# A change to a kernel

A Trainium2 kernel in raw Bass. Each change is traced through the code before it is run; then its result is given, and at the end why.

## The inputs

From the reference program:

~~~python
D_MODEL = 1024
BATCH = 1
SEQ = 1024
DEPTH = 2
GRID_W = 64
Q_BLOCK = 128
HEAD_DIM = 64
N_HEADS_A = 8
N_KV_A = 2
N_HEADS_B = 4
MLA_Q_RANK = 192
MLA_KV_RANK = 128
MLA_NOPE = 64
MLA_ROPE = 32
MLA_V = 64
N_HEADS_C = 4
DIFF_QK = 32
DIFF_V = 64
D_FF = 2816
CONV_W = 3
ROPE_BASE = 10000.0
EPS = 1e-6
A_WIDTH = N_HEADS_A * HEAD_DIM + 2 * N_KV_A * HEAD_DIM
B_WIDTH = MLA_Q_RANK + MLA_KV_RANK + MLA_ROPE
C_WIDTH = 2 * N_HEADS_C * 2 * DIFF_QK + N_HEADS_C * DIFF_V
IN_WIDTH = A_WIDTH + B_WIDTH + C_WIDTH
MIX_WIDTH = N_HEADS_A * HEAD_DIM + N_HEADS_B * MLA_V + N_HEADS_C * DIFF_V
kernel_name = 'hybrid_parallel_heads_encoder'
_drawn_inputs = setup_inputs
def setup_inputs(seed: int = 0) -> dict:
    key = jax.random.key(seed)
    ks = jax.random.split(key, 21)
    def nrm(k, shape, scale):
        return scale * jax.random.normal(k, shape, jnp.float32)
    def gain(k, shape):
        return 1.0 + 0.02 * jax.random.normal(k, shape, jnp.float32)
    L = DEPTH
    return dict(
        x=jax.random.normal(ks[0], (BATCH, SEQ, D_MODEL), jnp.float32),
        norm_attn=gain(ks[1], (L, D_MODEL)),
        w_in=nrm(ks[2], (L, D_MODEL, IN_WIDTH), D_MODEL ** -0.5),
        q_norm_a=gain(ks[3], (L, HEAD_DIM)),
        k_norm_a=gain(ks[4], (L, HEAD_DIM)),
        q_a_norm_b=gain(ks[5], (L, MLA_Q_RANK)),
        w_uq_b=nrm(ks[6], (L, MLA_Q_RANK, N_HEADS_B * (MLA_NOPE + MLA_ROPE)), MLA_Q_RANK ** -0.5),
        kv_a_norm_b=gain(ks[7], (L, MLA_KV_RANK)),
        w_ukv_b=nrm(ks[8], (L, MLA_KV_RANK, N_HEADS_B * (MLA_NOPE + MLA_V)), MLA_KV_RANK ** -0.5),
        lambda_q1_c=nrm(ks[9], (L, DIFF_QK), 0.1),
        lambda_k1_c=nrm(ks[10], (L, DIFF_QK), 0.1),
        lambda_q2_c=nrm(ks[11], (L, DIFF_QK), 0.1),
        lambda_k2_c=nrm(ks[12], (L, DIFF_QK), 0.1),
        subln_c=gain(ks[13], (L, DIFF_V)),
        w_out=nrm(ks[14], (L, MIX_WIDTH, D_MODEL), MIX_WIDTH ** -0.5),
        norm_ffn=gain(ks[15], (L, D_MODEL)),
        w_up=nrm(ks[16], (L, D_MODEL, 2 * D_FF), D_MODEL ** -0.5),
        conv_w=nrm(ks[17], (L, CONV_W, 2 * D_FF), CONV_W ** -0.5),
        conv_b=nrm(ks[18], (L, 2 * D_FF), 0.01),
        w_down=nrm(ks[19], (L, D_FF, D_MODEL), D_FF ** -0.5),
        final_norm=gain(ks[20], (D_MODEL,)),
    )
def setup_inputs(seed=0):
    import zlib
    import numpy as np
    out = dict(_drawn_inputs(seed))
    spreads = {}
    factors = {'norm_attn': 2.745,
     'q_norm_a': 8.0,
     'k_norm_a': 8.0,
     'q_a_norm_b': 8.0,
     'kv_a_norm_b': 8.0,
     'lambda_q1_c': 4.842,
     'lambda_k1_c': 8.0,
     'subln_c': 5.061,
     'norm_ffn': 2.681,
     'conv_b': 5.476,
     'final_norm': 2.952}
    for name, (base, spread) in spreads.items():
        noise = np.random.default_rng([zlib.crc32(name.encode()), seed]).standard_normal(out[name].shape)
        drawn = base * np.exp(spread * noise) if base else spread * noise
        out[name] = __import__('jax').numpy.asarray(drawn.astype(out[name].dtype))
    for name, factor in factors.items():
        out[name] = (out[name] * factor).astype(out[name].dtype)
    return out
~~~

## The kernel

This version passes the check below. Parts that the changes do not touch are left out, as marked.

~~~python
from contextlib import ExitStack
import numpy as np
import concourse.bass as bass
from concourse import mybir
F32 = mybir.dt.float32
F32R = mybir.dt.float32r
F16 = mybir.dt.float16
ALU = mybir.AluOpType
ACT = mybir.ActivationFunctionType
AX = mybir.AxisListType
P = 128
L, T, D = 2, 1024, 1024
KT = D // P
TT = T // P
HALF = 512
# ... lines 16 to 20 left out
FT = FF // P
# ... lines 22 to 55 left out
V_CONV = V_LAM + 4 * CQK
V_LI = V_CONV + 4 * 2 * FT
VW = V_LI + 2
C_ID, C_ONE, C_BLK, C_SC, C_EPS = 0, P, 2 * P, 3 * P, 3 * P + 4
# ... lines 60 to 88 left out
def build(nc, x_in, first_gain, w_in, w_uq, w_ukv, w_out, w_up, w_down, vecs, consts, dist, rope_a, rope_b, out):
# ... lines 90 to 95 left out
    v_d, vc_d = dram("v_d", (2, T, (NKV + NB) * HD)), dram("vc_d", (T, NC * HD))
    x_d = dram("x_d", (KT, P, T))
    ctx = ExitStack()
    with ctx:
        def sb(stack, name, shape, dt=F32):
            return stack.enter_context(nc.sbuf_tensor(name, shape, dt))
# ... lines 102 to 107 stand in the diff
        ident, ones, blk = cst[:, C_ID:C_ID + P], cst[:, C_ONE:C_ONE + P], cst[:, C_BLK:C_BLK + P]
        eps = cst[:, C_EPS:C_EPS + 1]
        ph13 = ExitStack()
        xT, rstd = sb(ph13, "xT", [P, KT, T]), sb(ph13, "rstd", [P, T])
        ph1 = ExitStack()
        ra, rb_ = sb(ph1, "ra", [P, 2, T]), sb(ph1, "rb_", [P, 2, T])
        z, sq, r = sb(ph1, "z", [P, 2, T]), sb(ph1, "sq", [P, T]), sb(ph1, "r", [P, T])
        e = sb(ph1, "e", [P, 2, T])
        rg = sb(ph1, "rg", [P, 4, T], F32R)
        ch, cl = sb(ph1, "ch", [P, 3, T], F32R), sb(ph1, "cl", [P, 3, T], F32R)
        wqh, wql = sb(ph1, "wqh", [P, 2, 384], F32R), sb(ph1, "wql", [P, 2, 384], F32R)
        wkh, wkl = sb(ph1, "wkh", [P, 512], F32R), sb(ph1, "wkl", [P, 512], F32R)
        ph1.close()
        ph3 = ExitStack()
        w1h, w1l = sb(ph3, "w1h", [P, 2 * KT * P], F32R), sb(ph3, "w1l", [P, 2 * KT * P], F32R)
        draw = sb(ph3, "draw", [P, 2, D])
        dnh, dnl = sb(ph3, "dnh", [P, 2, D], F32R), sb(ph3, "dnl", [P, 2, D], F32R)
        ah, al = sb(ph3, "ah", [P, QUAD, T], F32R), sb(ph3, "al", [P, QUAD, T], F32R)
        u, cv = sb(ph3, "u", [P, 2, T + 2]), sb(ph3, "cv", [P, 2, T])
        sq3 = sb(ph3, "sq3", [P, T])
# ... lines 128 to 130 left out
        xr = sb(ring_stack, "xr", [P, 2 * (SLOTS - 2), T], F32R)
        ring_stack.close()
        ckv, swap = xT[:, KT - 1, :], xT[:, KT - 2, :]
        ph2 = ExitStack()
        stack = [[sb(ph2, f"stack{p}{s}", [P, T], F32R) for s in range(4)] for p in range(2)]
        nrm, osum = sb(ph2, "nrm", [P, HALF]), sb(ph2, "osum", [P, HALF])
        pth, ptl = sb(ph2, "pth", [P, NPT, HALF], F32R), sb(ph2, "ptl", [P, NPT, HALF], F32R)
        prob1a = sb(ph2, "prob1a", [P, 2, T])
        vst1 = sb(ph2, "vst1", [P, TT, P], F32R)
        dtab = sb(ph2, "dtab", [P, DW + P], F16)
        ptf = sb(ph2, "ptf", [P, NPT, HALF])
        vfull0 = sb(ph2, "vfull0", [P, TT, P])
        prob1b = sb(ph2, "prob1b", [P, 2, T])
        vfull = [vfull0, sb(ph2, "vfull1", [P, TT, P])]
        prob = sb(ph2, "prob", [P, 2, 4, T])
        vst = [sb(ph2, "vst0", [P, TT, P], F32R), vst1]
        nmx = sb(ph2, "nmx", [P, 2, 8])
        dinv = sb(ph2, "dinv", [P, 4])
        croot, cinv = sb(ph2, "croot", [P, 4 * TT]), sb(ph2, "cinv", [P, 4 * TT])
        rsum, rinv = sb(ph2, "rsum", [P, 2, 8]), sb(ph2, "rinv", [P, 2, 8])
        ph2.close()
        ps = ctx.enter_context(nc.psum_tensor("ps", [P, 8, HALF], F32))
        def sem(name):
# ... lines 154 to 162 stand in the diff
        sq_ready, sq_free, job_ready, job_free = sem("sq_ready"), sem("sq_free"), sem("job_ready"), sem("job_free")
        r_free, latent_ready, out_ready = sem("r_free"), sem("latent_ready"), sem("out_ready")
        roped, split_hi, split_lo, ring_stored = sem("roped"), sem("split_hi"), sem("split_lo"), [sem(f"ring_stored{i}") for i in range(SLOTS)]
        x_stored, rope_loaded = sem("x_stored"), sem("rope_loaded")
        stack_full, v_full = [sem("stack_full0"), sem("stack_full1")], [sem("v_full0"), sem("v_full1")]
        dtab_loaded = sem("dtab_loaded")
        scores_done, max_done, exp_done, mixed = sem("scores_done"), sem("max_done"), sem("exp_done"), sem("mixed")
        trans_done, pt_hi, pt_lo, av_done = sem("trans_done"), sem("pt_hi"), sem("pt_lo"), sem("av_done")
        ratio_done, map_scaled, mixed_first, dinv_done, norm_done, norm_copied, part_copied, o_read, o_ready, mix_hi, mix_lo = (
            sem(n) for n in ("ratio_done", "map_scaled", "mixed_first", "dinv_done", "norm_done", "norm_copied", "part_copied", "o_read", "o_ready", "mix_hi", "mix_lo"))
        lam_exp = sem("lam_exp")
        up_full, up_hi, up_lo, dn_full, dn_hi, dn_lo = (sem(n) for n in ("up_full", "up_hi", "up_lo", "dn_full", "dn_hi", "dn_lo"))
        out_full = [sem("out_full0"), sem("out_full1")]
        x_back = [sem(f"x_back{t}") for t in range(KT)]
        c_summed, c_squared, c_stat, c_root, c_inverted, c_repeated, c_spread, c_normed, c_hi, c_lo = (
            sem(n) for n in ("c_summed", "c_squared", "c_stat", "c_root", "c_inverted", "c_repeated", "c_spread", "c_normed", "c_hi", "c_lo"))
        op_done, stat_done, root_done, rstd_done = sem("op_done"), sem("stat_done"), sem("root_done"), sem("rstd_done")
        up_done, u_ready, tap_mid, conv_done, silu_done, prod_done, a_hi, a_lo = (
            sem(n) for n in ("up_done", "u_ready", "tap_mid", "conv_done", "silu_done", "prod_done", "a_hi", "a_lo"))
        down_done, y_done = sem("down_done"), sem("y_done")
        fin_ready, fin_trans, fin_copied, out_stored = sem("fin_ready"), sem("fin_trans"), sem("fin_copied"), [sem(f"out_stored{i}") for i in range(4)]
        def settle(eng):
            eng.sem_inc(settled[eng.engine.name], 1)
# ... lines 186 to 223 left out
        READY = [x for x in JOB_LIST if x[0] not in ("scq", "sckv", "sa")]
        NR = len(READY)
        def ready_no(kind, a):
            return READY.index((kind, a))
        def item_no(t):
            return ITEMS.index(t)
        stage = [z[:, 0, :], z[:, 1, :], e[:, 0, :], e[:, 1, :], ra[:, 0, :], ra[:, 1, :], rb_[:, 0, :], rb_[:, 1, :]]
        def out_slot(t):
# ... lines 232 to 237 stand in the diff
        LOADED0, VALUES0 = {}, {}
        for hh in range(0, NB + NC + NA, 2):
            g = HEADS[hh][0]
            LOADED0.setdefault(g, LOADED[0])
            VALUES0.setdefault(g, VALUES[0])
# ... lines 243 to 300 left out
        def mix_at(t_, x):
            p0, c0 = HD * x["par"], x["half"] * HALF
            return t_[p0:p0 + HD, bass.ds(x["tile"], 1), c0:c0 + HALF].rearrange("p a n -> p (a n)")
        block = ctx.enter_context(nc.Block())
        @block.sync
        def _(sp):
# ... lines 307 to 313 stand in the diff
                    sp.wait_ge(w_lo, l * NI + n - 1)
                    settle(sp)
                it, w, full = ITEMS[n], wslot(wraw, n % 2), wraw_full[n % 2]
                if it == "uq":
                    sp.dma_start(w[:, 0:384], w_uq[bass.ds(row, 1), 0:P, :].rearrange("a p n -> p (a n)")).then_inc(full, 16)
                    sp.dma_start(w[0:QR - P, 384:768], w_uq[bass.ds(row, 1), P:QR, :].rearrange("a p n -> p (a n)")).then_inc(full, 16)
                elif it == "ukv":
# ... lines 321 to 323 left out
            for n in range(4):
                raw_load(0, n, wait=n >= 2)
            meet(sp, 0, 0)
            for l in range(L):
                sp.dma_start(vec[:, :], vecs[bass.ds(l, 1), :, :].rearrange("a p n -> p (a n)")).then_inc(vec_loaded, 16)
# ... lines 329 to 331 left out
                sp.dma_start(x_d.rearrange("k p t -> p k t"), xT[:, :, :]).then_inc(x_stored, 16)
                def store_event(kind, a):
                    n = event_no(kind, a)
                    stored = ring_stored[SLOT_OF[n]]
                    if (kind, a) in WHOLE:
                        sp.wait_ge(job_free, l * len(FREED) + free_no(kind, a))
                        i = [t for t in range(NT) if TILES[t][0] == "vc"].index(a)
                        sp.dma_start(vc_d.rearrange("(m p) c -> p m c", p=P)[:, :, i * P:(i + 1) * P],
                                     ring(kind, a, 0).bitcast(F32).rearrange("p (m c) -> p m c", m=TT)).then_inc(stored, 16)
                        return
                    for s, ready in enumerate((split_hi, split_lo)):
                        sp.wait_ge(ready, l * len(SPLITS) + split_no(kind, a))
                        src = ring(kind, a, s).bitcast(F32)
                        if kind in ("tr", "tv"):
                            c0 = 0 if kind == "tv" else (1 + a) * P
                            sp.dma_start(v_d[s].rearrange("(m p) c -> p m c", p=P)[:, :, c0:c0 + P],
                                         src.rearrange("p (m c) -> p m c", m=TT)).then_inc(stored, 16)
                        elif kind == "uq":
                            dst = qr_d[s] if a == 0 else qn_d[s, (a - 1) * P:a * P, :]
                            sp.dma_start(dst, src).then_inc(stored, 16)
                        elif kind == "ukv":
                            sp.dma_start(kn_d[s, a * P:(a + 1) * P, :], src).then_inc(stored, 16)
                        elif kind == "kr":
                            sp.dma_start(kr_d[s], src[KR0:KR1, :]).then_inc(stored, 16)
                        else:
# ... lines 357 to 359 left out
                            sp.dma_start(dst[s, i * P:(i + 1) * P, :], src).then_inc(stored, 16)
# ... lines 361 to 448 left out
                for t in range(KT):
                    sp.dma_start(xT[:, t, :], x_d[t]).then_inc(x_back[t], 16)
# ... lines 451 to 464 left out
                for n in range(4):
                    raw_load(l + 1, n, wait=n >= 2, row=(l + 1) % L)
                meet(sp, l, 1)
                settle(sp)
            for t in range(KT):
                sp.wait_ge(fin_copied, t + 1)
                sp.dma_start(out.rearrange("(m p) d -> p m d", p=P)[:, :, t * P:(t + 1) * P],
                             out_slot(t).rearrange("p (m d) -> p m d", m=TT)).then_inc(out_stored[t % 4], 16)
# ... lines 473 to 475 left out
        def _(pool):
            def add_squares(n0, s0, sq_bufs):
                for t in range(1, KT):
                    pool.wait_ge(x_squared, n0 + t + 1)
                    if t > 1:
                        pool.wait_ge(sq_added, s0 + t - 1)
                    pool.tensor_tensor(rstd[:, :], rstd[:, :], sq_bufs[t % len(sq_bufs)], ALU.add).then_inc(sq_added, 1)
            def lo_item(l, n):
                it, w = ITEMS[n], wslot(wraw, n % 2)
                pool.wait_ge(w_hi, l * NI + n + 1)
                if it == "uq":
                    pool.tensor_tensor(wql[:, 0, :], w[:, 0:384], wqh[:, 0, :].bitcast(F32), ALU.subtract)
                    pool.tensor_tensor(wql[0:64, 1, :], w[0:64, 384:768], wqh[0:64, 1, :].bitcast(F32), ALU.subtract).then_inc(w_lo, 1)
                elif it == "ukv":
                    pool.tensor_tensor(wkl[:, :], w[:, 0:512], wkh[:, :].bitcast(F32), ALU.subtract).then_inc(w_lo, 1)
                else:
# ... lines 492 to 498 stand in the diff
                    lo_item(l, n)
                def scale_output(x):
                    rows = slice(HD * x["par"], HD * x["par"] + HD)
                    if x["group"] == "C":
                        return
                    pool.wait_ge(o_read, l * NAB + x["ab"] + 1 + O_CREDIT)
                    pool.wait_ge(norm_copied, l * NU + x["u"] + 1 + N_CREDIT)
                    pool.tensor_tensor(osum[rows, :], osum[rows, :], nrm[rows, :], ALU.mult).then_inc(o_ready, 1)
                    pool.wait_ge(o_ready, l * NU + x["u"] + 1 + O_CREDIT)
                def lo_mix(x):
                    rows = slice(HD * x["par"], HD * x["par"] + HD)
                    pool.wait_ge(mix_hi, l * NU + x["u"] + 1)
                    pool.tensor_tensor(mix_at(xgl, x), osum[rows, :], mix_at(xgh, x).bitcast(F32), ALU.subtract).then_inc(mix_lo, 1)
                    pool.wait_ge(mix_lo, l * NU + x["u"] + 1 + MIX_CREDIT)
                def mix_maps(x, q):
# ... lines 514 to 516 left out
                    pool.tensor_scalar(second_map(q), second_map(q), rinv[:, b, 2 * q + 1:2 * q + 2], None, ALU.mult).then_inc(map_scaled, 1)
# ... lines 518 to 520 left out
                def sum_c():
                    for c in range(2):
                        pool.tensor_tensor(prob1a[:, c, :], xgh[:, 6 + c, :].bitcast(F32), xgl[:, 6 + c, :].bitcast(F32), ALU.add).then_inc(c_summed, 1)
# ... lines 524 to 536 left out
                def lo_out(t):
                    pool.wait_ge(up_hi, l * (KT + FT) + t + 1)
                    pool.tensor_tensor(wslot(w0l, t % 2), wslot(wraw, t % 2), wslot(w0h, t % 2).bitcast(F32), ALU.subtract).then_inc(up_lo, 1)
# ... lines 540 to 547 left out
                def lo_up(f, par):
                    pool.wait_ge(up_hi, l * (KT + FT) + KT + f + 1)
                    pool.tensor_tensor(up_weights(par)[1][:, :], wraw[:, :], up_weights(par)[0][:, :].bitcast(F32), ALU.subtract).then_inc(up_lo, 1)
                def lo_down(g):
                    pool.wait_ge(dn_hi, l * GROUPS + g + 1)
                    pool.tensor_tensor(dnl[:, :, :], draw[:, :, :], dnh[:, :, :].bitcast(F32), ALU.subtract).then_inc(dn_lo, 1)
                def add_square(t):
                    pool.wait_ge(x_squared, l * 16 + 8 + t + 1)
                    if t > 1:
                        pool.wait_ge(sq_added, l * 14 + 7 + t - 1)
                    pool.tensor_tensor(rstd[:, :], rstd[:, :], sq3[:, :], ALU.add).then_inc(sq_added, 1)
# ... lines 559 to 569 left out
                add_squares(l * 16 + 16, l * 14 + 14, [cv[:, 0, :], cv[:, 1, :]])
                meet(pool, l, 1)
        @block.scalar
        def _(act):
            def gained(t, gain, final):
                act.wait_ge(*final)
                act.activation(xgh[:, t, :], xT[:, t, :], ACT.Identity, scale=gain[:, t:t + 1]).then_inc(xg_hi, 1)
            def square(t, final, s0, *bufs):
                act.wait_ge(*final)
                if t > len(bufs):
                    act.wait_ge(sq_added, s0 + t - len(bufs))
                act.activation(rstd[:, :] if t == 0 else bufs[t % len(bufs)], xT[:, t, :], ACT.Square).then_inc(x_squared, 1)
            def hi_item(l, n, wait=True):
                it, w = ITEMS[n], wslot(wraw, n % 2)
                act.wait_ge(wraw_full[n % 2], (l * RAWS[n % 2] + raw_dmas(n)) * 16)
                if it == "uq":
                    act.activation(wqh[:, 0, :], w[:, 0:384], ACT.Copy)
                    act.activation(wqh[0:64, 1, :], w[0:64, 384:768], ACT.Copy).then_inc(w_hi, 1)
                elif it == "ukv":
                    act.activation(wkh[:, :], w[:, 0:512], ACT.Copy).then_inc(w_hi, 1)
                else:
# ... lines 591 to 602 stand in the diff
                    act.activation(two(dst), ps[:, 4 + 2 * (j % 2):6 + 2 * (j % 2), :], ACT.Sqrt, bias=bias, scale=scale).then_inc(job_free, 1)
                def ring_free(kind, a):
                    n = event_no(kind, a)
                    before = [m for m in range(n) if SLOT_OF[m] == SLOT_OF[n]]
                    if before:
                        act.wait_ge(ring_stored[SLOT_OF[n]], (l * RINGS[SLOT_OF[n]] + ring_dmas(before[-1])) * 16)
                    elif SLOT_OF[n] >= 2:
                        act.wait_ge(x_stored, l * 16 + 16)
                def hi_event(kind, a):
                    rows = slice(0, P)
                    if kind == "uq":
                        act.wait_ge(roped, l + 1)
                        src = e[:, 0, :]
                    elif kind == "kr":
                        act.wait_ge(out_ready, l * len(OUTS) + out_no(a))
                        src, rows = e[:, 1, :], slice(KR0, KR1)
                    else:
                        src = z[:, a % 2, :]
# ... lines 621 to 625 left out
                    act.activation(ring(kind, a, 0)[rows, :], src[rows, :], ACT.Copy).then_inc(split_hi, 1)
                def job(kind, a):
                    j = job_no(kind, a)
                    if kind in ("scq", "sckv", "sa"):
                        act.wait_ge(sq_free, l * len(SQUARED) + {"scq": 2, "sckv": 3}.get(kind) if kind != "sa" else l * len(SQUARED) + SQUARED.index(a) + 1)
# ... lines 631 to 637 stand in the diff
                            act.wait_ge(latent_ready, l * 2 + 1)
                        elif kind == "sa" and a == A_TILES[0]:
                            act.wait_ge(latent_ready, l * 2 + 2)
                        elif kind == "sa":
                            act.wait_ge(out_ready, l * len(OUTS) + out_no(a) - 1)
                        if kind == "sa" and TILES[a][0] == "aq":
                            root(j, r[:, :], 1.0, cst[:, C_EPS + 1:C_EPS + 2])
                            return
                        root(j, r[:, :], {"sx": 1.0 / D, "scq": 1.0 / QR, "sckv": 1.0 / KVR, "sa": 1.0 / HD}[kind])
                    elif kind == "uq" and a == 0:
                        act.activation(two(e[:, 0, :]), src, ACT.Copy, scale=SCALE_B).then_inc(job_free, 1)
                    elif kind == "uq":
                        ring_free(kind, a)
                        act.activation(two(ring(kind, a, 0)), src, ACT.Copy, scale=SCALE_B).then_inc(split_hi, 1)
                    elif kind == "ukv" and a < 2:
                        ring_free(kind, a)
                        act.activation(two(ring(kind, a, 0)), src, ACT.Copy).then_inc(split_hi, 1)
                    elif kind == "ukv":
                        act.wait_ge(split_lo, l * len(SPLITS) + (split_no("uq", 0) if a == 3 else split_no("kr", 1)))
                        act.activation(two(e[:, 3 - a, :]), src, ACT.Copy).then_inc(job_free, 1)
                    else:
                        ring_free(kind, a)
                        s4 = src.rearrange("p b (m c) -> p (b m) c", m=4)
                        dst = ring(kind, a, 0).rearrange("p (m c) -> p m c", m=TT)
                        if (kind, a) in WHOLE:
                            act.activation(dst.bitcast(F32), s4, ACT.Copy).then_inc(job_free, 1)
                        else:
                            act.activation(dst, s4, ACT.Copy).then_inc(split_hi, 1)
                def exp_item(x, i):
                    it, b = x["item0"] + i, x["half"]
                    act.wait_ge(max_done, l * NS + it + 1)
                    if x["group"] == "C":
# ... lines 670 to 678 left out
                        scale = -1.0
                    else:
                        dst, scale = prob[:, b, i, :], 1.0
                    act.activation(two(dst), score_banks(i), ACT.Exp, bias=nmx[:, b, i:i + 1],
                                   scale=scale, accum_out=rsum[:, b, i:i + 1]).then_inc(exp_done, 1)
                nxt = 2
                for t in range(NT):
# ... lines 686 to 704 left out
                    if t in SQUARED:
# ... lines 706 to 709 left out
                        act.activation(sq[0:rows, :], (ckv if t == 2 else z[:, t % 2, :])[0:rows, :], ACT.Square).then_inc(sq_ready, 1)
                    if t - 1 in A_TILES:
                        hi_event("z", t - 1)
                def copy_norm(x):
                    act.wait_ge(norm_done, l * NU + x["u"] + 1)
                    act.wait_ge(o_ready, l * NU + x["u"] + O_CREDIT)
                    act.activation(nrm[:, :], ps[:, 7 - x["half"], :], ACT.Copy).then_inc(norm_copied, 1)
                def copy_part(x):
# ... lines 718 to 722 left out
                    act.activation(osum[there, :], ps[here, 6 + x["half"], :], ACT.Copy).then_inc(part_copied, 1)
                def hi_mix(x):
                    act.wait_ge(o_ready, l * NU + x["u"] + 1 + O_CREDIT)
                    rows = slice(HD * x["par"], HD * x["par"] + HD)
                    act.activation(mix_at(xgh, x), osum[rows, :], ACT.Copy).then_inc(mix_hi, 1)
                def act_unit(x, prev, nx, after):
                    for s in range(8):
# ... lines 730 to 737 left out
                        act.activation((ptf if x["group"] == "C" else pth)[:, s % NPT, :], ps[:, 4 + s % 2, :], ACT.Copy).then_inc(pt_hi, 1)
# ... lines 739 to 746 left out
                        if x["k"] == NU - 1 and s < 2:
                            act.wait_ge(c_summed, l * 2 + s + 1)
                            act.activation(prob1b[:, s, :], prob1a[:, s, :], ACT.Square).then_inc(c_squared, 1)
                        if x["k"] == NU - 1 and s == 5:
                            act.wait_ge(c_stat, l * 2 + 2)
                            act.activation(croot[:, :], ps[:, 2, 0:4 * TT], ACT.Sqrt, bias=eps, scale=1.0 / HD).then_inc(c_root, 1)
                        if x["k"] == NU - 1 and s >= 6:
                            c = s - 6
                            act.wait_ge(c_inverted, l + 1)
                            act.activation(crep[c].rearrange("p (m n) -> p m n", n=HD), cinv[:, 2 * TT * c:2 * TT * (c + 1)].unsqueeze(2).to_broadcast([P, 2 * TT, HD]),
                                           ACT.Copy).then_inc(c_repeated, 1)
                def hi_out(t):
# ... lines 759 to 763 left out
                    act.activation(wslot(w0h, t % 2), wslot(wraw, t % 2), ACT.Copy).then_inc(up_hi, 1)
# ... lines 765 to 769 left out
                for c in range(2):
                    act.wait_ge(c_normed, l * 2 + c + 1)
                    act.activation(xgh[:, 6 + c, :], prob1b[:, c, :], ACT.Copy).then_inc(c_hi, 1)
                hi_mix(last)
                def hi_up(f, par):
# ... lines 775 to 779 left out
                    act.activation(up_weights(par)[0][:, :], wraw[:, :], ACT.Copy).then_inc(up_hi, 1)
                def hi_down(g):
# ... lines 782 to 786 left out
                    act.activation(down_weights(g)[0], draw[:, :, :], ACT.Copy).then_inc(dn_hi, 1)
# ... lines 788 to 792 left out
                act.wait_ge(vec_loaded, l * 16 + 16)
# ... lines 794 to 799 left out
                act.activation(two(sq3[:, :]), ps[:, 4:6, :], ACT.Sqrt, bias=eps, scale=1.0 / D).then_inc(root_done, 1)
                hi_down(0)
                def mid_tap(f, c):
# ... lines 803 to 805 left out
                    act.activation(cv[:, c, :], u[:, c, 1:T + 1], ACT.Identity,
                                   scale=vec[:, bass.ds(f + (V_CONV + 2 * FT + c * FT), 1)],
                                   bias=vec[:, bass.ds(f + (V_CONV + 6 * FT + c * FT), 1)]).then_inc(tap_mid, 1)
# ... lines 809 to 811 left out
                def hi_a(m, q):
# ... lines 813 to 815 left out
                    act.activation(ah[:, q, :], cv[:, 0, :], ACT.Copy).then_inc(a_hi, 1)
# ... lines 817 to 830 left out
                for n in range(2):
                    hi_item(l + 1, n, wait=False)
                for t in range(KT):
                    final = (y_done, (l + 1) * (16 * GROUPS) - 16 + 2 * t + 2)
                    gained(t, vec[:, V_NEXT:V_NEXT + KT], final)
                    square(t, final, l * 14 + 14, cv[:, 0, :], cv[:, 1, :])
                meet(act, l, 1)
            act.wait_ge(stat_done, L + 1)
            act.activation(r[:, 0:TT], ps[:, 4, 0:TT], ACT.Sqrt, bias=eps, scale=1.0 / D).then_inc(root_done, 1)
            for t in range(KT):
                if t >= 2:
                    act.wait_ge(fin_trans, t - 1)
                act.activation(z[:, t % 2, :], xT[:, t, :], ACT.Identity, scale=vec[:, V_NEXT + t:V_NEXT + t + 1]).then_inc(fin_ready, 1)
        @block.vector
        def _(dve):
            step = Steps(dve, dve_step)
            for s, n in ((pt_lo, PT_CREDIT), (exp_done, EXP_CREDIT), (av_done, AV_CREDIT), (o_read, O_CREDIT), (o_ready, O_CREDIT), (norm_copied, N_CREDIT), (mix_lo, MIX_CREDIT)):
                for c in range(n):
                    dve.memset(small[64:65, 6:7], 0.0).then_inc(s, 1)
                    dve.wait_ge(s, c + 1)
            def lo_gained(t, n, gain):
                dve.wait_ge(xg_hi, n)
                dve.scalar_tensor_tensor(xgl[:, t, :], xT[:, t, :], gain[:, t:t + 1], xgh[:, t, :].bitcast(F32),
# ... lines 854 to 864 stand in the diff
                    dve.wait_ge(proj_done, l * NT + t + 1)
                    zz = ckv if t == 2 else z[:, t % 2, :]
                    if t == 2:
                        dve.wait_ge(x_stored, l * 16 + 16)
                    if ("z", t - 2) in SPLITS:
                        dve.wait_ge(split_lo, l * len(SPLITS) + split_no("z", t - 2))
                    if t == 14:
                        dve.wait_ge(job_ready, l * NR + ready_no("tv", 12) + 1)
                    if t == 1:
                        dve.tensor_tensor(two(z[0:CQ1, 1, :]), ps[0:CQ1, 2:4, :], two(rstd[0:CQ1, :]), ALU.mult)
                        dve.tensor_tensor(two(e[KR0:KR1, 1, :]), ps[KR0:KR1, 2:4, :], two(rstd[KR0:KR1, :]), ALU.mult).then_inc(z_ready, 1)
                        dve.wait_ge(z_ready, l * NT + t + 1)
                        return
                    for b in range(2):
                        src, dst, rs = ps[:, 2 * (t % 2) + b, :], zz[:, b * HALF:(b + 1) * HALF], rstd[:, b * HALF:(b + 1) * HALF]
                        if TILES[t][0] == "cq_":
                            i = C_TILES.index(t) // 2
                            ins = dve.scalar_tensor_tensor(dst, src, cst[:, C_SC + i:C_SC + i + 1], rs, ALU.mult, ALU.mult)
                        else:
                            ins = dve.tensor_tensor(dst, src, rs, ALU.mult)
                    ins.then_inc(z_ready, 1)
                    dve.wait_ge(z_ready, l * NT + t + 1)
                def rope(v, tab, r0, r1, shift, other):
# ... lines 888 to 890 left out
                    step(dve.tensor_tensor(other[r0:r1, :], other[r0:r1, :], tab[r0:r1, 1, :], ALU.mult))
                    step(dve.tensor_tensor(v[r0:r1, :], v[r0:r1, :], tab[r0:r1, 0, :], ALU.mult))
# ... lines 893 to 898 left out
                def wait_root(kind, a=0):
                    dve.wait_ge(job_free, l * len(FREED) + free_no(kind, a))
                def lo_event(kind, a):
                    dve.wait_ge(split_hi, l * len(SPLITS) + split_no(kind, a))
                    hi, lo = ring(kind, a, 0), ring(kind, a, 1)
                    src = None
                    if (kind, a) in JOB_LIST:
                        j = job_no(kind, a)
                        src = ps[:, 4 + 2 * (j % 2):6 + 2 * (j % 2), :]
                    if kind == "uq" and a:
                        ins = dve.scalar_tensor_tensor(two(lo), src, SCALE_B, two(hi.bitcast(F32)), ALU.mult, ALU.subtract)
                    elif kind == "ukv":
                        ins = dve.tensor_tensor(two(lo), src, two(hi.bitcast(F32)), ALU.subtract)
                    elif kind in ("tr", "tv"):
                        ins = dve.tensor_tensor(lo.rearrange("p (m c) -> p m c", m=TT), src.rearrange("p b (m c) -> p (b m) c", m=4),
                                                hi.bitcast(F32).rearrange("p (m c) -> p m c", m=TT), ALU.subtract)
                    else:
                        rows = slice(KR0, KR1) if kind == "kr" else slice(0, P)
                        src = {"uq": e[:, 0, :], "kr": e[:, 1, :]}.get(kind, z[:, a % 2, :])
                        ins = dve.tensor_tensor(lo[rows, :], src[rows, :], hi[rows, :].bitcast(F32), ALU.subtract)
                    ins.then_inc(split_lo, 1)
                def per_head(t):
                    wait_root("sa", t)
                    zz = z[:, t % 2, :]
                    g = V_QG if TILES[t][0] == "aq" else V_KG
                    step(dve.reciprocal(r[:, :], r[:, :]))
                    step(dve.scalar_tensor_tensor(zz, zz, vec[:, g:g + 1], r[:, :], ALU.mult, ALU.mult))
                    rope(zz, ra, 0, P, 16, r).then_inc(out_ready, 1)
                    dve.wait_ge(out_ready, l * len(OUTS) + out_no(t))
                def max_item(x, i):
                    b = x["half"]
                    dve.wait_ge(scores_done, l * NS + x["item0"] + i + 1)
                    src = score_banks(i)
                    if x["group"] == "C":
                        if x["u"] == U_C and i == 0:
                            dve.wait_ge(dtab_loaded, l * 16 + 16)
                        off = T - P - P * (4 * b + i // 2)
                        settle(dve)
                        dve.tensor_tensor_reduce(src, src, two(dtab[:, off:off + T]), SLOPES[x["h"]], 3.0e38, ALU.add, ALU.min,
                                                 nmx[:, b, i:i + 1]).then_inc(max_done, 1)
# ... lines 939 to 945 stand in the diff
                dve.wait_ge(vec_loaded, l * 16 + 16)
                for i in range(2):
                    a, b = V_LAM + 2 * i * CQK, V_LAM + (2 * i + 1) * CQK
                    step(dve.tensor_tensor(vec[:, a:a + CQK], vec[:, a:a + CQK], vec[:, b:b + CQK], ALU.mult))
                    step(dve.tensor_reduce(small[:, i:i + 1], vec[:, a:a + CQK], AX.X, ALU.add))
                step(dve.tensor_tensor(small[:, 5:6], vec[:, V_SUB:V_SUB + 1], vec[:, V_LI + 1:V_LI + 2], ALU.mult))
                evacuate(2)
                wait_root("scq")
                step(dve.reciprocal(r[:, :], r[:, :]))
# ... lines 955 to 958 left out
                wait_root("sckv")
                step(dve.reciprocal(r[:, :], r[:, :]))
# ... lines 961 to 969 left out
                dve.wait_ge(job_free, l * len(FREED) + free_no("uq", 0))
# ... lines 971 to 987 left out
                def mix_maps(x, i):
# ... lines 989 to 997 left out
                    dve.scalar_tensor_tensor(prob[:, b, i, :], second_map(i), rinv[:, b, c], prob[:, b, i, :],
                                             ALU.mult, ALU.add).then_inc(mixed, 1)
                def reciprocal_sums(x):
# ... lines 1001 to 1005 left out
                    dve.reciprocal(dinv[:, 0:4], sums).then_inc(dinv_done, 1)
                def sum_output(x):
                    rows, there = slice(HD * x["par"], HD * x["par"] + HD), part_rows(x)[1]
                    if x["group"] == "C":
# ... lines 1010 to 1012 left out
                        dve.tensor_tensor(osum[rows, :], ps[rows, 6 + x["half"], :], nrm[rows, :], ALU.mult).then_inc(o_ready, 1)
# ... lines 1014 to 1016 left out
                def dve_unit(x, prev, nx, after):
                    for s in range(8):
# ... lines 1019 to 1027 left out
                        if x["group"] != "C":
                            dve.wait_ge(pt_hi, l * (8 * NU) + x["u"] * 8 + s + 1)
                            dve.tensor_tensor(ptl[:, s % NPT, :], ps[:, 4 + s % 2, :], pth[:, s % NPT, :].bitcast(F32), ALU.subtract).then_inc(pt_lo, 1)
# ... lines 1031 to 1034 left out
                        if x["k"] == NU - 1 and s == 5:
                            dve.wait_ge(c_root, l + 1)
                            dve.reciprocal(cinv[:, :], croot[:, :]).then_inc(c_inverted, 1)
                def scale_c(c):
                    dve.wait_ge(c_spread, l * 2 + c + 1)
                    dve.scalar_tensor_tensor(two(prob1b[:, c, :]), two(prob1a[:, c, :]), small[:, 5:6], ps[:, 2 * c:2 * c + 2, :],
                                             ALU.mult, ALU.mult).then_inc(c_normed, 1)
                def lo_c(c):
                    dve.wait_ge(c_hi, l * 2 + c + 1)
                    dve.tensor_tensor(xgl[:, 6 + c, :], prob1b[:, c, :], xgh[:, 6 + c, :].bitcast(F32), ALU.subtract).then_inc(c_lo, 1)
# ... lines 1045 to 1054 left out
                for t in range(KT):
                    dve.wait_ge(op_done, l * KT + t + 1)
                    dve.wait_ge(x_back[t], l * 16 + 16)
                    dve.tensor_tensor(two(xT[:, t, :]), ps[:, 2 * (t % 2):2 * (t % 2) + 2, :], two(xT[:, t, :]), ALU.add).then_inc(x_final, 1)
# ... lines 1059 to 1061 left out
                dve.reciprocal(rstd[:, :], sq3[:, :]).then_inc(rstd_done, 1)
# ... lines 1063 to 1081 left out
                def gate_value(f):
                    dve.wait_ge(silu_done, l * FT + f + 1)
                    dve.tensor_tensor(cv[:, 0, :], cv[:, 0, :], cv[:, 1, :], ALU.mult).then_inc(prod_done, 1)
                def lo_a(f, q):
                    dve.wait_ge(a_hi, l * FT + f + 1)
                    dve.tensor_tensor(al[:, q, :], cv[:, 0, :], ah[:, q, :].bitcast(F32), ALU.subtract).then_inc(a_lo, 1)
                def lo_up(f, par):
                    dve.wait_ge(up_hi, l * (KT + FT) + KT + f + 1)
                    dve.tensor_tensor(up_weights(par)[1][:, :], wraw[:, :], up_weights(par)[0][:, :].bitcast(F32), ALU.subtract).then_inc(up_lo, 1)
                def lo_down(g):
                    dve.wait_ge(dn_hi, l * GROUPS + g + 1)
                    hi, lo = down_weights(g)
                    dve.tensor_tensor(lo, draw[:, :, :], hi.bitcast(F32), ALU.subtract).then_inc(dn_lo, 1)
# ... lines 1095 to 1135 left out
                for j in range(16):
                    add_down(GROUPS - 1, j)
                    if j % 2:
                        dve.wait_ge(y_done, l * (16 * GROUPS) + 16 * (GROUPS - 1) + j + 1)
                        if j > 2:
                            lo_gained(j // 2 - 1, l * 16 + 16 + j // 2, vec[:, V_NEXT:V_NEXT + KT])
                lo_gained(KT - 1, l * 16 + 24, vec[:, V_NEXT:V_NEXT + KT])
                meet(dve, l, 1)
            dve.wait_ge(root_done, L + 1)
            dve.reciprocal(r[:, TT:2 * TT], r[:, 0:TT]).then_inc(rstd_done, 1)
            dve.wait_ge(rstd_done, L + 1)
            for t in range(KT):
                dve.wait_ge(fin_trans, t + 1)
                if t >= 4:
                    dve.wait_ge(out_stored[t % 4], 16 * (t // 4))
                dve.tensor_tensor(out_slot(t).rearrange("p (m d) -> p m d", m=TT),
                                  ps[:, 2 * (t % 2):2 * (t % 2) + 2, :].rearrange("p b (m d) -> p (b m) d", m=4),
                                  r[:, TT:2 * TT].unsqueeze(2).to_broadcast([P, TT, P]), ALU.mult).then_inc(fin_copied, 1)
# ... lines 1154 to 1166 stand in the diff
                for n, (a, x_) in enumerate(((wh_, xh), (wl_, xh), (wh_, xl))):
                    for b in range(2):
                        ins = pe.matmul(outs[b], a, x_[:, b * HALF:(b + 1) * HALF], start=start and n == 0, stop=stop and n == 2)
                return ins
            for l in range(L):
                def project(t):
# ... lines 1173 to 1180 stand in the diff
                            pe.wait_ge(xg_lo, l * 16 + k + 1)
                        ins = three(outs, wslot(w0h, t % 2)[:, k * P:(k + 1) * P], wslot(w0l, t % 2)[:, k * P:(k + 1) * P],
                                    xgh[:, k, :], xgl[:, k, :], k == 0, k == KT - 1)
                    ins.then_inc(proj_done, 1)
                def bank(j, b):
                    return ps[:, 4 + 2 * (j % 2) + b, :]
                def squares_sum(j, n, lhsT, src, start, stop):
                    pe.wait_ge(sq_ready, l * len(SQUARED) + n + 1)
                    for b in range(2):
                        ins = pe.matmul(bank(j, b), lhsT, src[:, b * HALF:(b + 1) * HALF], start=start, stop=stop)
                    return ins
                def job(kind, a):
                    j = job_no(kind, a)
                    if j >= 2:
                        if JOB_LIST[j - 2] in FREED:
# ... lines 1196 to 1202 stand in the diff
                    elif kind == "scq":
                        squares_sum(j, 1, ones[0:64, :], sq[0:64, :], False, True).then_inc(sq_free, 1)
                        ins = None
                    elif kind in ("sckv", "sa"):
                        n = 2 if kind == "sckv" else SQUARED.index(a)
                        squares_sum(j, n, ones if kind == "sckv" else blk, sq[:, :], True, True).then_inc(sq_free, 1)
                        ins = None
                    elif kind == "uq":
# ... lines 1211 to 1216 left out
                    elif kind == "ukv":
# ... lines 1218 to 1222 left out
                    else:
                        if kind == "tr":
                            pe.wait_ge(job_free, l * len(FREED) + free_no("ukv", 2 + a))
                            src = e[:, 1 - a, :]
                        else:
                            pe.wait_ge(z_ready, l * NT + a + 1)
                            src = z[:, a % 2, :]
# ... lines 1230 to 1254 left out
                for t in range(NT):
# ... lines 1256 to 1260 left out
                    if t == 1:
                        squares_sum(job_no("scq", 0), 0, ones, sq[:, :], True, False).then_inc(sq_free, 1)
# ... lines 1263 to 1332 left out
                pe.wait_ge(job_free, (l + 1) * len(FREED))
# ... lines 1334 to 1339 left out
                def out_tile(t):
# ... lines 1341 to 1344 left out
                    else:
                        pe.wait_ge(x_final, l * KT + KT + t - 1)
# ... lines 1347 to 1358 left out
                def up(f, par):
# ... lines 1360 to 1362 left out
                    if first and f == 0:
                        pe.wait_ge(x_final, l * KT + KT + KT)
                        for k in range(KT):
                            pe.wait_ge(xg_lo, l * 16 + 8 + k + 1)
# ... lines 1367 to 1401 left out
                def pe_step(m, q):
                    f = m * QUAD + q
                    up(f, q % 2)
                    if isinstance(f, int) and f == 0:
                        pe.wait_ge(sq_added, l * 14 + 14)
# ... lines 1407 to 1495 left out
~~~

## The check

Each version is built for the chip and then run in the instruction-level simulator with its race detector on. The run must end, and the outputs must be finite and agree with the reference within bounds. A version can fail by a data race, a semaphore race, a deadlock, NaN or inf, wrong values, a read of memory that it has not written, or a refusal by the build. The simulator fills memory that was never written with NaN and refuses most reads of bytes that still belong to an earlier tile.

## Change 1, to the kernel above

~~~diff
--- before.py
+++ after.py
@@ -102,6 +102,7 @@
         vec, cst = sb(ctx, "vec", [P, VW]), sb(ctx, "cst", [P, CW])
         gain0 = sb(ctx, "gain0", [P, KT])
         small = sb(ctx, "small", [P, 10])
+        xsum, xroot, xinv = (sb(ctx, n, [P, TT]) for n in ("xsum", "xroot", "xinv"))
         xgh, xgl = sb(ctx, "xgh", [P, KT, T], F32R), sb(ctx, "xgl", [P, KT, T], F32R)
         wraw = sb(ctx, "wraw", [P, 2 * KT * P])
         w0h, w0l = sb(ctx, "w0h", [P, 2 * KT * P], F32R), sb(ctx, "w0l", [P, 2 * KT * P], F32R)
@@ -154,9 +155,10 @@
             return ctx.enter_context(nc.semaphore(name))
         fence = sem("fence")
         settled = {n: sem("settled_" + n) for n in ("PE", "DVE", "Activation", "Pool", "SP")}
-        x_loaded, const_loaded, vec_loaded = sem("x_loaded"), sem("const_loaded"), sem("vec_loaded")
+        const_loaded, vec_loaded = sem("const_loaded"), sem("vec_loaded")
         dve_step = sem("dve_step")
-        xt_done = sem("xt_done")
+        xt_done, xt_copied, x_root, x_inverted = sem("xt_done"), sem("xt_copied"), sem("x_root"), sem("x_inverted")
+        x_in_full = [sem(f"x_in_full{m}") for m in range(TT)]
         x_final, x_squared, sq_added, xg_hi, xg_lo = (sem(n) for n in ("x_final", "x_squared", "sq_added", "xg_hi", "xg_lo"))
         wraw_full = [sem("wraw_full0"), sem("wraw_full1")]
         w_hi, w_lo, proj_done, z_ready = sem("w_hi"), sem("w_lo"), sem("proj_done"), sem("z_ready")
@@ -232,6 +234,8 @@
             return (e, ra)[t // 2 % 2][:, t % 2, :]
         def score_banks(i):
             return ps[:, 2 * ((i + 1) % 2):2 * ((i + 1) % 2) + 2, :]
+        def first_banks(t):
+            return ps[:, 2 * (t % 4):2 * (t % 4) + 2, :]
         def two(ap):
             return ap.rearrange("p (b n) -> p b n", b=2)
         LOADED, VALUES = [0, 0], [0, 0]
@@ -307,7 +311,7 @@
             sp.dma_start(cst[:, :], consts).then_inc(const_loaded, 16)
             sp.dma_start(gain0[:, :], first_gain).then_inc(const_loaded, 16)
             for m in range(TT):
-                sp.dma_start(stage[m], x_in[m * P:(m + 1) * P, :]).then_inc(x_loaded, 16)
+                sp.dma_start(stage[m], x_in[m * P:(m + 1) * P, :]).then_inc(x_in_full[m], 16)
             def raw_load(l, n, wait=True, row=None):
                 row = l if row is None else row
                 if wait:
@@ -492,7 +496,7 @@
                     pool.tensor_tensor(wslot(w0l, it % 2), w, wslot(w0h, it % 2).bitcast(F32), ALU.subtract).then_inc(w_lo, 1)
             for n in range(2):
                 lo_item(0, n)
-            add_squares(0, 0, [sq[:, :]])
+            pool.sem_inc(sq_added, KT - 1)
             meet(pool, 0, 0)
             for l in range(L):
                 for n in range(2, NI):
@@ -591,12 +595,19 @@
                     if wait:
                         act.wait_ge(proj_done, l * NT + it - 1)
                     act.activation(wslot(w0h, it % 2), w, ACT.Copy).then_inc(w_hi, 1)
-            for n in range(2):
-                hi_item(0, n, wait=False)
             act.wait_ge(const_loaded, 32)
             for t in range(KT):
-                gained(t, gain0, (x_final, t + 1))
-                square(t, (x_final, t + 1), 0, sq[:, :])
+                act.wait_ge(xt_done, t + 1)
+                act.activation(two(xgh[:, t, :]), first_banks(t), ACT.Identity, scale=gain0[:, t:t + 1]).then_inc(xg_hi, 1)
+                if t >= KT // 2:
+                    act.activation(two(xT[:, t, :]), first_banks(t), ACT.Copy).then_inc(xt_copied, 1)
+                if t < 2:
+                    hi_item(0, t, wait=False)
+            for m in range(TT):
+                act.wait_ge(x_in_full[m], 16)
+                act.activation(sq[:, :], stage[m], ACT.Square, accum_out=xsum[:, m:m + 1]).then_inc(x_squared, 1)
+            act.wait_ge(x_squared, TT)
+            act.activation(xroot[:, :], xsum[:, :], ACT.Sqrt, bias=eps, scale=1.0 / D).then_inc(x_root, 1)
             meet(act, 0, 0)
             for l in range(L):
                 def root(j, dst, scale, bias=eps):
@@ -631,7 +642,9 @@
                     else:
                         act.wait_ge(job_ready, l * NR + ready_no(kind, a) + 1)
                     src = ps[:, 4 + 2 * (j % 2):6 + 2 * (j % 2), :]
-                    if kind in ("sx", "scq", "sckv", "sa"):
+                    if kind == "sx" and l == 0:
+                        act.activation(two(rstd[:, :]), src, ACT.Copy).then_inc(job_free, 1)
+                    elif kind in ("sx", "scq", "sckv", "sa"):
                         if kind == "scq":
                             act.wait_ge(r_free, l + 1)
                         elif kind == "sckv":
@@ -854,11 +867,16 @@
                                          ALU.mult, ALU.subtract).then_inc(xg_lo, 1)
             dve.wait_ge(const_loaded, 32)
             for t in range(KT):
-                dve.wait_ge(xt_done, t + 1)
-                dve.tensor_copy(two(xT[:, t, :]), ps[:, 2 * (t % 2):2 * (t % 2) + 2, :]).then_inc(x_final, 1)
-                if t:
-                    lo_gained(t - 1, t, gain0)
-            lo_gained(KT - 1, KT, gain0)
+                if t < KT // 2:
+                    dve.wait_ge(xt_done, t + 1)
+                    dve.tensor_copy(two(xT[:, t, :]), first_banks(t)).then_inc(x_final, 1)
+                dve.wait_ge(xg_hi, t + 1)
+                dve.scalar_tensor_tensor(two(xgl[:, t, :]), first_banks(t), gain0[:, t:t + 1], two(xgh[:, t, :].bitcast(F32)),
+                                         ALU.mult, ALU.subtract).then_inc(xg_lo, 1)
+            dve.wait_ge(x_root, 1)
+            dve.reciprocal(xinv[:, :], xroot[:, :]).then_inc(x_inverted, 1)
+            dve.wait_ge(xt_copied, KT // 2)
+            dve.sem_inc(x_final, KT // 2)
             meet(dve, 0, 0)
             for l in range(L):
                 def evacuate(t):
@@ -939,7 +957,10 @@
                     else:
                         dve.tensor_reduce(nmx[:, b, i:i + 1], src, AX.XY, ALU.max, negate=True).then_inc(max_done, 1)
                 wait_root("sx")
-                dve.reciprocal(rstd[:, :], r[:, :]).then_inc(r_free, 1)
+                if l == 0:
+                    dve.sem_inc(r_free, 1)
+                else:
+                    dve.reciprocal(rstd[:, :], r[:, :]).then_inc(r_free, 1)
                 dve.wait_ge(r_free, l + 1)
                 evacuate(0)
                 evacuate(1)
@@ -1154,13 +1175,19 @@
         @block.tensor
         def _(pe):
             pe.wait_ge(const_loaded, 32)
-            for t in range(KT):
-                if t == 0:
-                    pe.wait_ge(x_loaded, 16 * TT)
-                if t >= 2:
-                    pe.wait_ge(x_final, t - 1)
+            def first_transpose(t, m):
+                return pe.transpose(ps[:, 2 * (t % 4) + m // 4, m % 4 * P:(m % 4 + 1) * P], stage[m][:, t * P:(t + 1) * P], ident)
+            for m in range(TT):
+                pe.wait_ge(x_in_full[m], 16)
+                for t in range(KT // 2):
+                    ins = first_transpose(t, m)
+                    if m == TT - 1:
+                        ins.then_inc(xt_done, 1)
+            for t in range(KT // 2, KT):
+                pe.wait_ge(x_final, t - 3)
+                pe.wait_ge(xg_lo, t - 3)
                 for m in range(TT):
-                    ins = pe.transpose(ps[:, 2 * (t % 2) + m // 4, (m % 4) * P:(m % 4 + 1) * P], stage[m][:, t * P:(t + 1) * P], ident)
+                    ins = first_transpose(t, m)
                 ins.then_inc(xt_done, 1)
             pe.drain().then_inc(fence, 1)
             def three(outs, wh_, wl_, xh, xl, start, stop):
@@ -1173,8 +1200,13 @@
                     pe.wait_ge(w_lo, l * NI + item_no(t) + 1)
                     if t >= 2:
                         pe.wait_ge(z_ready, l * NT + t - 1)
-                    if t == 0:
+                    if t == 0 and l == 0:
+                        pe.wait_ge(xg_lo, 5)
+                        pe.wait_ge(xt_copied, 1)
+                    elif t == 0:
                         pe.wait_ge(x_final, l * KT + KT)
+                    elif t == 1 and l == 0:
+                        pe.wait_ge(xt_copied, KT // 2)
                     outs = [ps[:, 2 * (t % 2) + b, :] for b in range(2)]
                     for k in range(KT):
                         if t == 0:
@@ -1196,7 +1228,12 @@
                             pe.wait_ge(job_free, l * len(FREED) + free_no(*JOB_LIST[j - 2]))
                         else:
                             pe.wait_ge(split_lo, l * len(SPLITS) + split_no(*JOB_LIST[j - 2]))
-                    if kind == "sx":
+                    if kind == "sx" and l == 0:
+                        pe.wait_ge(xt_copied, KT // 2)
+                        pe.wait_ge(x_inverted, 1)
+                        for m in range(TT):
+                            ins = pe.transpose(ps[:, 4 + m // 4, m % 4 * P:(m % 4 + 1) * P], xinv[:, m:m + 1].to_broadcast([P, P]), ident)
+                    elif kind == "sx":
                         pe.wait_ge(sq_added, l * 14 + 7)
                         for b in range(2):
                             ins = pe.matmul(bank(j, b), ones, rstd[:, b * HALF:(b + 1) * HALF], start=True, stop=True)
~~~

### Trace

1. Hunks in order:
 - adds `xsum`, `xroot`, `xinv`, each [P, 8] fp32.
 - drops `x_loaded`; adds `xt_copied`, `x_root`, `x_inverted`, `x_in_full[0..7]`.
 - adds `first_banks(t)`, pair 2*(t%4).
 - SP loads increment one semaphore per stage.
 - Pool: `add_squares` becomes `pool.sem_inc(sq_added, 7)`.
 - ACT prologue: makes `xgh` from PSUM, copies `xT` for t>=4, then squares the stages and takes a root.
 - ACT `sx` at l=0: copies PSUM to `rstd`.
 - DVE prologue: `xT` for t<4, `xgl` from PSUM, reciprocal to `xinv`, bulk `x_final`.
 - DVE at l=0: `sem_inc(r_free)`.
 - PE prologue: transposes over eight banks.
 - `project(0)` and `project(1)`: new waits at l=0.
 - `sx` job at l=0: eight transposes of broadcast `xinv`.

2. Space and semaphores. The buffers hold 3 × 32 = 96 bytes per partition. The total cannot be formed because sizes are left out. Semaphores rise by ten net against the 256 on the core, of which some are reserved; the full list is partly hidden, but the printed names stay under that.

3. PE first half. At m=0, after `x_in_full[0]` reaches 16, t=0..3 write banks 0, 2, 4, 6, columns 0:128. At m=3 they write columns 384:512 of those banks. At m=4 they move to banks 1, 3, 5, 7. At m=7, each t increments `xt_done`, giving 1..4. The Trainium skill's TensorE page says matmuls complete in program order, so `xt_done >= 1` covers all eight blocks of t=0. Each `x_in_full` semaphore belongs to one DMA, so 16 means landed.

4. PE second half. t=4 reuses banks 0, 1 after `x_final >= 1` and `xg_lo >= 1`. The readers of t=0 are ACT's Identity, DVE's copy and DVE's subtraction. `xg_lo` 1 follows `xg_hi` 1, so all three are covered. t=7 waits for 4 and 4, covering t=3. DVE supplies `x_final` 1..4 from the `t < KT // 2` copies, so there is no missing increment. ACT at t=0 needs only `xt_done` 1, DVE needs `xg_hi` 1, and PE then proceeds: no cycle.

5. Could `hi_item` stall the ring? ACT runs item 0 after t=0 and item 1 after t=1. It waits for `wraw_full`, whose first two loads use `wait=False`. Loads 2 and 3 need `w_lo`, which Pool gives after `w_hi`. The x loads were issued before them on SP. No loop arises.

6. Are two engines in one bank at once? At t=0 ACT's Identity and DVE's `tensor_copy` both start from `xt_done >= 1` and read banks 0, 1. At t=4..7, ACT's Copy and DVE's `scalar_tensor_tensor` both may run after `xg_hi`. Nothing orders either pair. The Trainium skill's PSUM page states that on silicon even ScalarE read against VectorE read on one bank and quadrant raises a collision. Both are reads, so no value depends on the order, and a memory race detector ordinarily needs a write. Whether the check counts this pair is unsettled by the printed text. It stays the main risk.

7. Operands. `xgl` takes one PSUM input and one SBUF input, so the limit of one PSUM tensor for VectorE holds. The formula x*gain minus the F32R value matches `lo_gained`. ACT reads PSUM and writes SBUF. `sq` is rewritten eight times by ACT alone; Pool no longer reads it. Distinct columns of `xsum` are all written before `wait_ge(x_squared, TT)`.

8. Is the norm right? `stage[m]` has tokens on partitions and D on the free axis, so column m sums 1024 squares per token. Root with 1/D and `eps`, then reciprocal, gives `xinv[j, m]`. Transposing the broadcast gives out[i, j] = xinv[j, m] at bank 4+m//4, column (m%4)*128+j, which is token m*128+j on every partition. ACT copies this into `rstd`. That equals what `evacuate` needs. `JOB_LIST` is left out; the hard-coded bank 4 fits `sx` as job 0, and a later job reading another pair would not.

9. PSUM reuse after the prologue. `project(0)` writes banks 0, 1, last held by t=4: `xg_lo >= 5` covers DVE and Identity, `xt_copied >= 1` covers ACT's copy. `project(1)` uses banks 2, 3, held by t=5: `xt_copied >= 4`, with the `xg_lo` waits of project(0) reaching 8. The `sx` job uses banks 4, 5, held by t=6: `xt_copied >= 4` and `x_inverted >= 1`, the reciprocal standing behind every subtraction on the strict DVE queue. The scq sum on banks 6, 7, held by t=7, comes after project(1) on PE, hence behind `xt_copied >= 4` and the `xg_lo` waits reaching 8. It is covered.

10. Counts. `x_squared` ends at 8 (TT equals KT); later waits use l*16+8+t+1. `sq_added` ends at 7; `add_square` at t=2 waits for 8, given by its t=1 add. `xg_hi` and `xg_lo` end at 8. `x_final` ends at 4+4. The bulk increment follows `xt_copied >= 4`, thus all `xt_done`, thus PE's wait for `x_final` 4, so the copies' increments are complete and no small wait remains open. `r_free` becomes 1 by `sem_inc`, then 2 by the reciprocal at l=1.

11. Is a removed wait still needed? `rstd` had Square and Pool writes; both are gone, and ACT's copy is its first writer, seen through `job_free` in `wait_root("sx")`. Stage buffers: z's first overwrite by `evacuate(0)` depends on sx, `x_inverted`, `x_root`, thus all squares, and all PE transposes are older. `ra` and `rb_` are loaded after the meeting presumably; the load and `meet` body are left out, but ACT has waited for `x_squared` and PE drains before its fence. `xT` for t>=4 is complete before DVE meets, by `xt_copied`.

12. Written bits: every transpose overwrites and none accumulates; project starts with start at k=0. A zero-step stationary read is plain repetition of a written column.

13. Weighing. All data dependencies close. The riskiest new access is the overwrite of banks 4, 5 in `sx`, closed by `pe.wait_ge(x_inverted, 1)` together with `xt_copied`. The remaining doubt is the unordered ACT and DVE reads of one bank, which would be a bank conflict if the detector counts reads against reads. The forecast is a pass with that reservation.

Verdict before the run: it passes the check (chance of passing: 71 in 100).

### Result

The version failed with a data race.

~~~text
PsumBankConflict: PSUM bank conflict (core 0): Activation READ(ps) and the earlier DVE READ(ps) both use PSUM bank 0, partitions 0-31, and nothing orders them: the earlier instruction is DVE instruction #15 and engine Activation is only synchronized with DVE instructions through #0.
Prior Instruction I-5454 : DVE TensorCopy wait:S[xt_done]>=1 out=[dt.float32@xT_set:[[8192, 128], [1, 1024]]] in=[dt.float32@ps_set:[[4096, 128], [1, 1024]]]  update:S[x_final]++1
Current Instruction I-1702 : ACT Activation wait:S[xt_done]>=1 out=[dt.float32r@xgh_set:[[8192, 128], [1, 1024]]] in=[dt.float32@ps_set:[[4096, 128], [1, 1024]], 0, dt.float32@gain0_set:[[8, 128], [1, 1]], 0] func=ActivationFunctionType.Identity  update:S[xg_hi]++1
~~~

## Trying a fix

Step 6 found this: DVE's `tensor_copy` (#15, I-5454) and Activation's `Identity` (I-1702) share only `xt_done >= 1` in bank 0, partitions 0-31. Its second pair, ACT's `Copy` against DVE's `scalar_tensor_tensor` for t>=4, needs ordering too.

~~~diff
--- before.py
+++ after.py
@@ -868,8 +868,10 @@
             dve.wait_ge(const_loaded, 32)
             for t in range(KT):
+                dve.wait_ge(xg_hi, t + 1)
                 if t < KT // 2:
                     dve.wait_ge(xt_done, t + 1)
                     dve.tensor_copy(two(xT[:, t, :]), first_banks(t)).then_inc(x_final, 1)
-                dve.wait_ge(xg_hi, t + 1)
+                else:
+                    dve.wait_ge(xt_copied, t - KT // 2 + 1)
                 dve.scalar_tensor_tensor(two(xgl[:, t, :]), first_banks(t), gain0[:, t:t + 1], two(xgh[:, t, :].bitcast(F32)),
                                          ALU.mult, ALU.subtract).then_inc(xg_lo, 1)
~~~

For t<4 both DVE reads now follow Identity; for t>=4 the subtraction follows Identity and Copy, as `xt_copied` reaches t-3 there. ACT waits only for PE, and PE only for the tile four earlier, so no cycle opens. No count or buffer changes. A fault hidden so far may show: ACT rewrites `sq` eight times without a wait, or left-out lines may rely on removed ordering. These weigh less than the closed fault. Chance of passing: 77 in 100.

The patched version failed with a data race.

~~~text
RaceCondition: Single-core race (core 0)
WRITE(sq) without proper synchronization with prior op WRITE(sq) which is Activation instruction #15, but this WRITE is only synchronized with Activation instructions through #6.
Prior Instruction I-1726 : ACT Activation wait:S[x_in_full0]>=16 out=[dt.float32@sq_set:[[1024, 128], [1, 1024]], dt.float32@xsum_set:[[8, 128], [1, 1]]] in=[dt.float32@z_set:[[2048, 128], [1, 1024]], 0, 1, 0] func=ActivationFunctionType.Square  update:S[x_squared]++1
Current Instruction I-1728 : ACT Activation wait:S[x_in_full1]>=16 out=[dt.float32@sq_set:[[1024, 128], [1, 1024]], dt.float32@xsum_set+1:[[8, 128], [1, 1]]] in=[dt.float32@z_set+1024:[[2048, 128], [1, 1024]], 0, 1, 0] func=ActivationFunctionType.Square  update:S[x_squared]++1
~~~

### A second try, on top of the first

The first fault is gone: the PSUM message no longer appears, and another fault that it hid now shows. Both operations are Activation's. I-1726 (#15) is the `Square` for m=0, I-1728 the one for m=1; each writes all 1024 columns of `sq[:, :]`. I-1728 waits only for `x_in_full1`, which a DMA increments, so Activation knows its own work through #6 only. Queue order alone does not satisfy the check for two Activation writes to the same bytes. The `xsum` outputs start one element apart and are not the fault. Change 1's stage loop brought it, since it reuses `sq` and waits for `x_squared` only after the loop. Each later square needs `x_squared >= m` first. That keeps the one scratch buffer, where eight buffers would cost space. No other printed prologue loop repeats an output unguarded.

~~~diff
--- before.py
+++ after.py
@@ -606,4 +606,6 @@
             for m in range(TT):
                 act.wait_ge(x_in_full[m], 16)
+                if m:
+                    act.wait_ge(x_squared, m)
                 act.activation(sq[:, :], stage[m], ACT.Square, accum_out=xsum[:, m:m + 1]).then_inc(x_squared, 1)
             act.wait_ge(x_squared, TT)
~~~

At m=1 Activation waits for one increment and at m=7 for seven, each given by squares already issued, so every rewrite of `sq` follows a finished one and no wait blocks. Later increments come after the wait on the same engine, and the total stays 8. No buffer or semaphore is added. The remaining doubt is a third fault in layer 0, at the `sx` transposes or the bulk `x_final` and `sq_added` increments; their printed orderings close. Chance of passing: 80 in 100.

The patched version passed the check.

The pass confirms both orderings together; the patched version was not run on a chip. The first removes the PSUM collision that a chip could meet; the second meets the check's rule on rewrites of `sq` and changes no result that the printed code uses. Together they keep all of change 1. Given up: for t < 4 DVE's copy may no longer overlap ACT's Identity, for t >= 4 DVE's subtraction may no longer overlap ACT's Copy, and successive squares may not overlap. DVE's `xt_done` wait is now implied by `xg_hi`. The first forecast's "ACT waits only for PE" is false: `hi_item` in that loop also waits for `wraw_full`.

## Why change 1 failed

Two rules decide the case. The Trainium skill's PSUM page says that two engines may not access one bank and quadrant at once, reads against reads included. It measured ScalarE-read with VectorE-read raising the error on 20 of 20 executes, with mostly wrong data returned. A chip would be harmed when the reads overlap, which the shared wait makes likely (not run). Before the change DVE alone read those banks, and `gained` and `square` read `xT` from SBUF after `x_final`.

The second rule is the check's: two Activation writes to the same SBUF bytes need a wait or an explicit drain between them, as queue order alone does not count. It does not extend to TensorE's accumulation: the matmuls in `three` write one PSUM bank repeatedly with no wait between them. Before the change each rewrite of `sq` waited for `sq_added`, which follows Pool's read of the square before it, itself behind `x_squared`. Change 1 removed that wait with the read. No printed instruction reads the squares that the new loop leaves in `sq`, so the order of these writes alone would not change a result; the used sums go to separate columns of `xsum`.

The trace in hindsight. Step 6 found both PSUM pairs, cited the PSUM page and called them the main risk, but then argued them away: "Both are reads, so no value depends on the order, and a memory race detector ordinarily needs a write." That assumed an ordinary memory race. The page says colliding readers mostly get wrong data, so the first half is false on a chip, and the check reports the bank conflict as a data race.

Step 7 saw the second fault's lines too: "`sq` is rewritten eight times by ACT alone; Pool no longer reads it." It took a single writer for safety, without asking which wait separates one rewrite from the next. The `wait_ge(x_squared, TT)` that the step cites comes after the loop and orders nothing inside it.

Step 13 opened with "All data dependencies close", demoted the pair to a "reservation" and forecast a pass. Its riskiest access, banks 4 and 5 in `sx`, was already ordered by the waits. Step 4's "all three are covered" holds, but only for PE's reuse of the banks, not between the two readers. The recounts in steps 2, 3 and 10 stand.

To carry over. When a change lets two engines access one PSUM bank and quadrant, as when an ACT read moves from an SBUF copy to banks that DVE also reads, check that semaphores order the two accesses, even when both only read; and when it removes the reader of a scratch buffer, check what still orders one rewrite after the last.
